# A change to a kernel

A Trainium2 kernel in Tile. Each change is traced through the code before it is run; then its result is given, and at the end why.

## The inputs

From the reference program:

~~~python
D_MODEL = 1024
BATCH = 1
SEQ = 2048
DEPTH = 1
N_ATTN_HEADS = 8
HEAD_DIM = 64
ATTN_WIDTH = N_ATTN_HEADS * HEAD_DIM
DILATED_PATTERNS = ((128, 1), (512, 4), (2048, 16))
SPAN = 128
MAX_DILATION = 16
PAD_MULT = MAX_DILATION * SPAN
LRU_WIDTH = D_MODEL // 2
N_LRU_BLOCKS = 8
LRU_BLOCK = LRU_WIDTH // N_LRU_BLOCKS
CONV_WIDTH = 4
LRU_C = 8.0
MIX_WIDTH = ATTN_WIDTH + LRU_WIDTH
IN_WIDTH = 3 * ATTN_WIDTH + 2 * LRU_WIDTH
D_FF = 4 * D_MODEL
NORM_EPS = 1e-6
kernel_name = "hybrid_dilated_attn_rglru_block"
_drawn_inputs = setup_inputs
def setup_inputs(seed: int = 0) -> dict:
    key = jax.random.key(seed)
    ks = jax.random.split(key, 20)
    f32 = jnp.float32
    def gain(k):
        return 1.0 + 0.05 * jax.random.normal(k, (DEPTH, D_MODEL), f32)
    u = jax.random.uniform(ks[10], (DEPTH, LRU_WIDTH), f32, 0.9, 0.999)
    a0 = u ** (1.0 / LRU_C)
    lru_lambda = jnp.log(a0) - jnp.log1p(-a0)
    return {
        "x": jax.random.normal(ks[0], (BATCH, SEQ, D_MODEL), f32),
        "mix_norm_pre": gain(ks[1]),
        "mix_norm_post": gain(ks[2]),
        "mlp_norm_pre": gain(ks[3]),
        "mlp_norm_post": gain(ks[4]),
        "w_in": jax.random.normal(ks[5], (DEPTH, D_MODEL, IN_WIDTH), f32) * D_MODEL ** -0.5,
        "conv_w": jax.random.normal(ks[6], (DEPTH, CONV_WIDTH, LRU_WIDTH), f32) * CONV_WIDTH ** -0.5,
        "conv_b": 0.01 * jax.random.normal(ks[7], (DEPTH, LRU_WIDTH), f32),
        "w_rgate": jax.random.normal(ks[8], (DEPTH, N_LRU_BLOCKS, LRU_BLOCK, LRU_BLOCK), f32) * LRU_BLOCK ** -0.5,
        "b_rgate": 0.01 * jax.random.normal(ks[9], (DEPTH, LRU_WIDTH), f32),
        "w_igate": jax.random.normal(ks[11], (DEPTH, N_LRU_BLOCKS, LRU_BLOCK, LRU_BLOCK), f32) * LRU_BLOCK ** -0.5,
        "b_igate": 0.01 * jax.random.normal(ks[12], (DEPTH, LRU_WIDTH), f32),
        "lru_lambda": lru_lambda,
        "w_out": jax.random.normal(ks[13], (DEPTH, MIX_WIDTH, D_MODEL), f32) * MIX_WIDTH ** -0.5,
        "w_ff_in": jax.random.normal(ks[14], (DEPTH, D_MODEL, D_FF), f32) * D_MODEL ** -0.5,
        "w_ff_out": jax.random.normal(ks[15], (DEPTH, D_FF, D_MODEL), f32) * D_FF ** -0.5,
    }
def setup_inputs(seed=0):
    import zlib
    import numpy as np
    out = dict(_drawn_inputs(seed))
    spreads = {}
    factors = {'b_rgate': 30.511, 'b_igate': 23.993}
    for name, (base, spread) in spreads.items():
        noise = np.random.default_rng([zlib.crc32(name.encode()), seed]).standard_normal(out[name].shape)
        drawn = base * np.exp(spread * noise) if base else spread * noise
        out[name] = __import__('jax').numpy.asarray(drawn.astype(out[name].dtype))
    for name, factor in factors.items():
        out[name] = (out[name] * factor).astype(out[name].dtype)
    return out
~~~

## The kernel

This version passes the check below. Parts that the changes do not touch are left out, as marked.

~~~python
import collections
import contextlib
import numpy as np
import concourse.bass as bass
import concourse.tile as tile
from concourse import mybir
F32 = mybir.dt.float32
F32R = mybir.dt.float32r
AF = mybir.ActivationFunctionType
ALU = mybir.AluOpType
PSUM = bass.MemoryType.PSUM
DRAM = bass.MemoryType.DRAM
P = 128
S = 2048
D = 1024
KT = D // P
TB = 512
NTB = S // TB
HD = 64
# ... lines 20 to 22 left out
HT = 1024
FT = DFF // P
FC = 2
NC = 4
MR = P // NC
NBH = HT // TB
NQH = HT // P
SQ2PI = 0.7978845608028654
EPS = 1e-6
NEG = -1.0e30
def f32(ap):
    return ap.bitcast(F32)
# ... lines 35 to 38 left out
def split(nc, hi, lo, src, lo_eng=None):
    return (nc.scalar.copy(out=hi, in_=src),
            (lo_eng or nc.vector).tensor_tensor(out=lo, in0=src, in1=f32(hi), op=ALU.subtract))
def rsqrt_mean(nc, pool, ss, k, name, eps, e=None):
# ... lines 43 to 56 left out
    if e is None:
        v.scalar_tensor_tensor(out=r, in0=t, scalar=1.5, in1=r0, op0=ALU.add, op1=ALU.mult)
    else:
        v.tensor_scalar(out=t, in0=t, scalar1=1.5, scalar2=None, op0=ALU.add)
        v.tensor_tensor(out=r, in0=t, in1=r0, op=ALU.mult)
    return r
def sumsq(nc, p, acc, src, name):
    junk = p.tile([P, src.shape[-1]], mybir.dt.bfloat16, tag="junk", bufs=1, name=f"junk_{name}")
    nc.scalar.activation(out=junk, in_=src, func=AF.Square, accum_out=acc)
class Project:
    def __init__(self, tc, p, pa, pl, bank, cst, scr, x, xT, g1, w_in):
        self.tc, self.nc, self.p, self.pa, self.bank, self.cst, self.scr = tc, tc.nc, p, pa, bank, cst, scr
        self.x, self.xT, self.w_in, self.pl, self.norm = x, xT, w_in, pl, {}
        self.h, self.bc, self.lo, self.due = [None] * NBH, [None] * NBH, tc.nc.gpsimd, []
        self.g1 = p.tile([P, KT], F32, tag="g1", name="g1_sb")
        self.g1_d = g1
    def load_w(self, hf, ct, lo_eng=None, px=None):
        nc, p = self.nc, px or self.p
        hi = p.tile([P, KT, P], F32R, tag="wH", bufs=4 if px else 2, name=f"wH{hf}_{ct}")
        lo = p.tile([P, KT, P], F32R, tag="wL", bufs=4 if px else 2, name=f"wL{hf}_{ct}")
        for half in range(2):
# ... lines 78 to 84 stand in the diff
        hi = p.tile([P, KT, P], F32R, tag="wH", bufs=4, name=f"wH0_{ct}")
        lo = p.tile([P, KT, P], F32R, tag="wL", bufs=4, name=f"wL0_{ct}")
        raws = [p.tile([P, KT // 2, P], F32, tag="wraw", bufs=6, name=f"wraw0_{ct}_{i}") for i in range(2)]
        jobs = list(START)
        def weights(k):
            while jobs and jobs[0][0] <= k:
                _, k0, k1 = jobs.pop(0)
                raw = raws[k0 // (KT // 2)][:, k0 % (KT // 2):k0 % (KT // 2) + k1 - k0, :]
                nc.sync.dma_start(out=raw, in_=self.w_in[ct, :, k0:k1, :])
                split(nc, hi[:, k0:k1, :], lo[:, k0:k1, :], raw)
        self.load_x(0, px, weights)
        return hi, lo
    def load_norm(self, tb, px=None):
# ... lines 98 to 101 left out
        ss = p.tile([P, 2, n], F32, tag="ss", bufs=2, name=f"ss{tb}")
        for j in range(n):
            for i in range(parts):
                if px:
                    t = px.tile([P, D], F32, tag="xn", bufs=4, name=f"xn{tb}_{j}")
                else:
                    t = self.pa.tile([P, TB], F32, tag="t512", bufs=3, name=f"xn{tb}_{j}_{i}")
                nc.sync.dma_start(out=t, in_=self.x[tb * TB + j * P:tb * TB + (j + 1) * P, i * w:(i + 1) * w])
                nc.scalar.activation(out=t, in_=t, func=AF.Square, accum_out=ss[:, i, j:j + 1])
        if parts == 2:
            nc.vector.tensor_tensor(out=ss[:, 0, :], in0=ss[:, 0, :], in1=ss[:, 1, :], op=ALU.add)
        self.norm[tb] = rsqrt_mean(nc, p, ss[:, 0, :], n, f"x{tb}", self.cst["eps"], nc.gpsimd if px else None)
# ... lines 114 to 122 stand in the diff
                raw = p.tile([P, TB], F32, tag=f"hL1_{k + SH - KT}", bufs=1, name=f"xr{tb}_{k}")
# ... lines 124 to 142 stand in the diff
        def made(j):
            dg.append((px or self.pa).tile([P, P], F32, tag="dg", bufs=2 if px else 1, name=f"dg{tb}_{j}"))
            nc.vector.tensor_scalar(out=dg[j], in0=self.cst["ident"], scalar1=r[:, j:j + 1], scalar2=None, op0=ALU.mult)
        def spread(j):
            if j == 0:
                pbc.append(self.bank("X", f"pbc{tb}"))
            nc.tensor.matmul(pbc[0][:, j * P:(j + 1) * P], self.cst["ones"], dg[j], start=True, stop=True)
            if j == TB // P - 1:
                nc.scalar.copy(out=bcast, in_=pbc[0])
        for j in range(TB // P):
            if px:
# ... lines 154 to 161 stand in the diff
        pe = self.nc.tensor
        z = self.bank(tag, f"z{hf}_{ct}_{b}")
        for k in range(KT):
            hh, hl = self.h[b][k]
            pe.matmul(z, hi[:, k, :], hh, start=(k == 0), stop=False)
            pe.matmul(z, hi[:, k, :], hl, start=False, stop=False)
            pe.matmul(z, lo[:, k, :], hh, start=False, stop=(k == KT - 1))
            yield z
    def stored(self, kind, hf, pr, b, z):
        nc, p, scr = self.nc, self.p, self.scr
        v, pe = nc.vector, nc.tensor
        n = f"{hf}_{kind}{pr}_{b}"
        cs = slice(b * TB, (b + 1) * TB)
        zn = self.pa.tile([P, TB], F32, tag="t512", bufs=3, name=f"zn{n}")
        if kind == "q":
            v.scalar_tensor_tensor(out=zn, in0=z, scalar=HD ** -0.5, in1=self.bc[b], op0=ALU.mult, op1=ALU.mult)
        else:
            v.tensor_tensor(out=zn, in0=z, in1=self.bc[b], op=ALU.mult)
# ... lines 180 to 190 stand in the diff
            for j in range(TB // P):
# ... lines 192 to 203 stand in the diff
        now = [d for d in self.due if d[0] <= 0]
        self.due = [d for d in self.due if d[0] > 0]
        for _, fn in now:
            fn()
    def stream(self, jobs, between):
        first = {"q": 0, "k": 4, "v": 8, "x": 12, "g": 16}
        jobs = [(int(t[0]), [(t[i], int(t[i + 1])) for i in range(1, len(t), 2)]) for t in jobs.split()]
        tiles = [(hf, kind, i) for hf, ts in jobs for kind, i in ts]
        loaded = {}
        def load():
            if tiles:
                hf, kind, i = tiles.pop(0)
                loaded[hf, kind, i] = self.load_w(hf, first[kind] + i)
        load()
        for hf, ts in jobs:
            for b in range(NBH):
                for kind, i in ts:
                    if b == 0:
                        load()
                    between(hf, kind, i, b)
                    for n, last in enumerate(self.product(hf, first[kind] + i, loaded[hf, kind, i], b)):
                        self.passed()
                        if n < KT - 1:
                            yield
                    if kind in "qkv":
                        self.stored(kind, hf, i, b, last)
                    elif kind == "x":
                        self.convolved(hf, i, b, last, 10)
                    else:
                        self.gated(hf, i, b, last)
                    yield
        while self.due:
            self.passed()
    def recurrent_consts(self, conv_w, conv_b, w_r, b_r, w_i, b_i, lam):
        nc, p = self.nc, self.pl
        v, s, g = nc.vector, nc.scalar, nc.gpsimd
        self.cw = p.tile([P, 4, 4], F32, tag="cw", name="cw")
        nc.gpsimd.dma_start(out=self.cw, in_=conv_w)
        vec = self.vec = {}
        for nm, a in (("cb", conv_b), ("br", b_r), ("bi", b_i), ("lam", lam)):
            vec[nm] = p.tile([P, 4], F32, tag=f"vec_{nm}", name=f"vec_{nm}")
# ... lines 245 to 252 left out
        nl, ab, e, q, q2, hs = [sp[:, i] for i in range(6)]
# ... lines 254 to 266 left out
        self.ncs = p.tile([P, 4], F32, tag="ncs", name="ncs")
        self.pcs = p.tile([P, 4], F32, tag="pcs", name="pcs")
# ... lines 269 to 272 left out
        self.xc, self.open = {}, {}
        self.tail = p.tile([P, 4, 3], F32, tag="tail", name="tail")
        v.memset(self.tail, 0.0)
        self.state = p.tile([P, 4], F32, tag="state", name="state")
        v.memset(self.state, 0.0)
    def begin(self, w, px):
# ... lines 279 to 282 left out
        def followed(c, b, wait):
            self.convolved(0, c, b, z["x", c, b], wait, px)
# ... lines 285 to 295 left out
        self.after(5, first)
        product("x", 0, 1, "P")
        product("g", 0, 1, "P")
        self.after(3, second)
# ... lines 300 to 303 left out
    def convolved(self, hf, c, b, zx, wait, px=None):
        nc, p = self.nc, px if px and c % 2 else self.pl
        v, s = nc.vector, nc.scalar
        n = f"{hf}_{c}_{b}"
# ... lines 308 to 321 stand in the diff
        v, s, pe = nc.vector, nc.scalar, nc.tensor
# ... lines 323 to 353 stand in the diff
        n = f"{hf}_{c}_{b}"
# ... lines 355 to 372 stand in the diff
    nc = tc.nc
    v, s, g, pe = nc.vector, nc.scalar, nc.gpsimd, nc.tensor
    ident = cst["ident"]
    NK = (hf + 1) * HT
    NX = 2 * (hf + 1)
# ... lines 378 to 383 left out
    def transpose_split(blocks, dst_h, dst_l, name):
# ... lines 385 to 387 left out
        split(nc, dst_h, dst_l, t[:, 0:len(blocks) * P])
# ... lines 389 to 395 left out
        tags, bufs, n = (("thA", "tlA"), 1, n) if part == "A" else (("thB", "tlB"), 2, n)
        return [p.tile([P, (8 if hf else n) * P], F32R, tag=t, bufs=bufs, name=f"{t}{hf}") for t in tags]
    def fold(dst, o, pat, **kw):
        t = p.tile([HD, TB], F32, tag="fold", bufs=1, name="fold")
        s.copy(out=t, in_=o[HD:P, :])
        v.tensor_tensor(out=dst, in0=o[0:HD, :].rearrange(pat, **kw), in1=t.rearrange(pat, **kw), op=ALU.add)
    def softmax_rows(st, u, cols, sp, sm, parts, mask, name):
        neg = p.tile([P, len(parts)], F32, tag="neg", bufs=4, name=f"neg{name}")
        for j, (c0, w) in enumerate(parts):
            v.tensor_tensor_reduce(out=sm[:, c0:c0 + w], in0=sp[:, c0:c0 + w], in1=mask[:, mask.shape[-1] - w:],
                                   scale=1.0, scalar=-3.0e38, op0=ALU.add, op1=ALU.max,
# ... lines 407 to 412 left out
        def exps(parts=list(parts)):
            for j, (c0, w) in enumerate(parts):
                s.activation(out=sm[:, c0:c0 + w], in_=sm[:, c0:c0 + w], func=AF.Exp, bias=neg[:, j:j + 1],
                             accum_out=st[:, 1, u, cols[j]:cols[j] + 1])
# ... lines 417 to 423 stand in the diff
        else:
            kh, kl = [p.tile([P, NK], F32R, tag=f"k{x}", bufs=2, name=f"k{x}{n_}") for x in "hl"]
        vb = p.tile([P, NX * NC, P], F32R, tag="vb", bufs=1 + hf, name=f"vb{n_}")
        qa = (pw or p).tile([P, HT], F32R, tag="w" if hf else "qa", bufs=WB if hf else 1, name=f"qa{n_}")
        yield qs, kh, kl, vb, qa
        nc.sync.dma_start(out=f32(qs), in_=f32(scr["q"][hf][pr][u].rearrange("a c t -> c a t")))
        def by_runs():
            for i in range(NBH):
                v.tensor_copy(out=qa[:, i * TB:(i + 1) * TB].rearrange("p (n c m) -> p n c m", c=NC, m=MR), in_=runs(qs)[:, i])
        yield
        for a, t in ((0, kh), (1, kl)):
# ... lines 435 to 446 stand in the diff
        na = pj.tile([P, HT], F32, tag="na", bufs=2, name=f"na{n_}")
        nb = pj.tile([P, HT], F32, tag="nb", bufs=1 + hf, name=f"nb{n_}")
        return st, na, nb
    def values_a(pr):
        n_ = f"{hf}_{pr}"
        va = p.tile([P, NQH + hf, 2 * P], F32R, tag="va", bufs=1, name=f"va{n_}")
        if hf:
            nc.sync.dma_start(out=f32(va[:, 0, :]), in_=f32(scr["v"][0][pr][TB:HT, :].rearrange("(c n m) d -> c m n d", c=NC, m=MR)[:, :, 3]))
        for c in range(NC):
            cs = slice(c * MR, (c + 1) * MR)
            for i in range(NBH):
                t0 = i * TB + c * P
                (g if hf else nc.sync).dma_start(out=f32(va[cs, hf + 4 * i:hf + 4 * i + 4, :]),
                                                 in_=f32(scr["v"][hf][pr][t0:t0 + P, :].rearrange("(n m) d -> m n d", m=MR)))
        return va
    def units(pr):
# ... lines 463 to 466 left out
        def head(u):
            def get(rest=True):
                pair_env()
                if u not in env:
                    env["l", u] = head_loads(pr, u)
                    env[u] = next(env["l", u])
                for _ in env["l", u]:
                    if not rest:
                        break
                else:
                    if "va" not in env:
                        env["va"] = values_a(pr)
                return env[u]
            return get
        def part_a(u, b):
# ... lines 482 to 485 left out
            def scores(b2):
# ... lines 487 to 492 left out
                for j in range(2):
# ... lines 494 to 499 left out
                    dst = sp[:, c0:c0 + w].rearrange("p (n c m) -> p n c m", c=NC, m=MR)
# ... lines 501 to 510 left out
            def turn(b2):
                if "p" not in loc:
                    loc["p"] = probs("A", 8)
                th, tl = loc["p"]
                sm, s0 = loc[b2]
                ts = slice(4 * b2 * P + s0, 4 * (b2 + 1) * P)
                transpose_split([sm[:, i:i + P] for i in range(s0, TB, P)], th[:, ts], tl[:, ts], f"{n_}_{b}_{b2}")
            def values():
                th, tl = loc["p"]
# ... lines 520 to 523 left out
                for i, (kb, c0, c1) in enumerate(keys):
                    j = c0 // (2 * P)
                    dst = o[:, j * P:j * P + c1 - c0]
                    for x in (th, tl):
# ... lines 528 to 533 stand in the diff
            n_ = f"{hf}_{2 * pr + u}"
            row = slice(u * HD, (u + 1) * HD)
            get, loc = head(u), {}
            slots = [(x, i) for x in range(NX) for i in range(2) if x <= 2 * hf + i]
# ... lines 538 to 542 left out
            def scores(i):
                qs, kh, kl, vb, qa = get()
# ... lines 545 to 555 left out
                dst = sp[:, c0:c0 + w].rearrange("p (x m) -> p x m", m=P)
# ... lines 557 to 660 left out
GB = 6
SB = 4
BANKS = {"P": 2, "X": 1, "B": 2, "T": 2, "O": 1}
RINGS = {"A": "PPX", "C": "TTO"}
class Shared:
# ... lines 666 to 668 left out
        return self.px.tile(list(shape), F32, tag="r", bufs=RB, name=name)
    def w(self, name, shape=(P, D)):
        return self.px.tile(list(shape), F32, tag="w", bufs=WB, name=name)
    def pair(self, name, shape):
        return [self.pg.tile(list(shape), F32R, tag=f"f{x}", bufs=GB, name=f"{name}{x}") for x in "HL"]
    def s(self, name, shape, dt=F32):
# ... lines 675 to 681 stand in the diff
        wo[k] = [p.tile([P, D], F32R, tag=f"wo{x}{k}", name=f"wo{x}{hf}_{k}") for x in "HL"]
    for k in order:
        hi, lo = wo[k]
        between()
        with tc.issue_after(cst["load"].ins) if hf else contextlib.nullcontext():
# ... lines 687 to 693 stand in the diff
        self.nc, self.st = nc, p.tile([P, 7], F32, tag="nm", bufs=bufs, name=f"nm_{name}")
        self.first, self.second = self.st[:, 0:1], self.st[:, 1:2]
    def half(self):
        e, st = self.nc.vector, self.st
        e.tensor_scalar(out=st[:, 2:3], in0=self.first, scalar1=1.0 / D, scalar2=EPS, op0=ALU.mult, op1=ALU.add)
        e.tensor_scalar(out=st[:, 3:4], in0=st[:, 2:3], scalar1=-0.5, scalar2=None, op0=ALU.mult)
    def full(self):
        v, st = self.nc.vector, self.st
        ss, c, h, r = self.second, st[:, 4:5], st[:, 5:6], st[:, 6:7]
        self.root = self.nc.scalar.activation(out=c, in_=ss, func=AF.Sqrt, scale=1.0 / D, bias=st[:, 2:3])
        v.tensor_scalar(out=h, in0=ss, scalar1=-0.5 / D, scalar2=st[:, 3:4], op0=ALU.mult, op1=ALU.add)
        v.reciprocal(out=c, in_=c)
        v.scalar_tensor_tensor(out=h, in0=c, scalar=h, in1=c, op0=ALU.mult, op1=ALU.mult)
        v.scalar_tensor_tensor(out=r, in0=h, scalar=1.5, in1=c, op0=ALU.add, op1=ALU.mult)
        return r
def mix_columns(nc, sh, scr, hf, order, t):
    mx = {}
    for g0 in range(0, KT, 4):
        n = f"{hf}_{t}_{g0}"
        hi, lo = sh.pair(f"m{n}", (P, 4, P))
        k0 = order[g0]
# ... lines 715 to 721 left out
        self.nc, self.sh, self.p, self.scr, self.hf, self.wo, self.order, self.x = tc.nc, sh, p, scr, hf, wo, order, x
        self.ahead = self.load(0)
        self.gb = []
        for n, src in (("2", g2), ("3", g3)):
# ... lines 726 to 729 left out
        pe, order = self.nc.tensor, self.order
        o = self.sh.bank("AC"[i], f"m{self.hf}_{t}_{i}")
        ds = slice(i * TB, (i + 1) * TB)
# ... lines 733 to 738 left out
    def load(self, t):
        tt = self.hf * NQH + t
        xt = self.sh.w(f"xt{tt}")
        self.nc.sync.dma_start(out=xt, in_=self.x[tt * P:(tt + 1) * P, :])
        return xt
# ... lines 744 to 748 left out
        half = [slice(i * TB, (i + 1) * TB) for i in range(2)]
# ... lines 750 to 752 left out
        x2 = sh.w(f"x2_{tt}")
# ... lines 754 to 758 left out
        for i, ds in enumerate(half):
# ... lines 760 to 767 left out
        for i, ds in enumerate(half):
# ... lines 769 to 786 left out
        self.nc, self.sh, self.hf, self.H = nc, sh, hf, {}
# ... lines 788 to 793 left out
    def split(self, b, src, cs, e=None):
        return split(self.nc, self.H[b][0][:, :, cs], self.H[b][1][:, :, cs], src[:, :, cs], lo_eng=e)
# ... lines 796 to 798 left out
        th, c = divmod(t, TB // P)
        cs = slice(c * P, (c + 1) * P)
# ... lines 801 to 818 left out
    def sums(self, e, cs):
        (b11, t3), (b21, _) = self.R
        e.tensor_tensor(out=b11[:, :, cs], in0=t3[:, :, cs], in1=b11[:, :, cs], op=ALU.add)
        e.tensor_tensor(out=b21[:, :, cs], in0=b21[:, :, cs], in1=b11[:, :, cs], op=ALU.subtract)
    def late(self, b):
        (t2, _), (t4, b22) = self.R
# ... lines 825 to 841 left out
        raw = []
        f = {}
        def load(f):
            if hf and j < 2:
                return None, None
            t = place[j] if f == 0 and j < 2 else sh.w(f"w1r{n}_{f}", (P, KT, P))
            nc.sync.dma_start(out=t, in_=w1[2 * j + f])
            return t[:, 0:KH], t[:, KH:KT]
# ... lines 850 to 899 left out
        s.copy(out=z11, in_=a)
# ... lines 901 to 904 left out
        s.copy(out=z12, in_=a)
# ... lines 906 to 908 left out
        s.copy(out=z22, in_=a)
# ... lines 910 to 953 left out
    order = ORDER2[hf]
    m_at = {m: i for i, m in enumerate(order)}
    left, right = slice(0, TB), slice(TB, D)
    def factors(m, j):
        parts = load(m, j)
        for hi, lo in parts:
            split_there(nc, hi, lo)
        return [*parts[0], *parts[1]]
    def load(m, j):
        n = f"{hf}_{m}_{j}"
        at = j if hf else (m_at[m] * NJ + j) % 4
        parts = []
        for x, src in (("a", scr["a"][hf][j][:, SCR[m]]),
                       ("b", scr["w2"][j][:, plain[m]] if m in plain else scr["b"][j][:, SCR_B[m]])):
            if at < GB // 2:
                hi, lo = sh.pair(f"{x}{n}", (P, TB))
            elif at < (GB + SB // 2) // 2:
                hi, lo = [sh.s(f"{x}{n}{y}", (P, TB), F32R) for y in "HL"]
            else:
                hi, lo = [p.tile([P, TB], F32R, tag="e", bufs=4 * NJ - 2 * GB - SB, name=f"{x}{n}{y}") for y in "HL"]
            with tc.issue_after(cst["load"].ins) if "load" in cst else contextlib.nullcontext():
                cst["load"] = nc.sync.dma_start(out=f32(lo), in_=src)
            parts.append((hi, lo))
        return parts
# ... lines 978 to 984 left out
        lo, hi = y[t], y[n4 + t]
        dst = {1: lo[:, left], 2: lo[:, left], 6: hi[:, left], 4: hi[:, left], 7: hi[:, right], 5: hi[:, right],
               3: lo[:, right]}[m]
# ... lines 988 to 992 left out
        g4b.append(p.tile([P, D], F32, tag="g4b", name=f"g4b{hf}"))
# ... lines 994 to 996 left out
        x2 = sh.w(f"x2e{tt}")
# ... lines 998 to 1020 left out
        for ds in (left, right):
# ... lines 1022 to 1027 left out
        x2 = load_x2(tt)
# ... lines 1029 to 1037 left out
        for ds in (left, right):
# ... lines 1039 to 1043 left out
        made, jobs = {}, []
# ... lines 1045 to 1121 left out
def interleave(units, rest, begin, gaps, pause=0):
    ends = []
# ... lines 1124 to 1133 left out
    for pr in range(NP):
        parts, ending, load = units(pr)
# ... lines 1136 to 1139 left out
    for _ in range(8):
# ... lines 1141 to 1145 left out
    for k, (_, turn, values, ending) in enumerate(todo):
# ... lines 1147 to 1183 left out
NJ = FT // 2
KH = KT // 2
ORDER2 = (1, 6, 5, 3, 2, 7, 4), (1, 2, 6, 7, 5, 4, 3)
START = ((0, 0, 2), (1, 2, 4), (3, 4, 8))
def trunk(tc, x, xT, g1, g2, g3, g4, w_in, conv_w, conv_b, w_r, b_r, w_i, b_i, lam, w_out, w1, w2,
# ... lines 1189 to 1191 left out
    def sb(name, side):
        return tc.tile_pool(name=name, bufs=1, side=side, reuse_waits="tile")
    def pp(name, side):
        return tc.tile_pool(name=name, bufs=1, side=side, space=PSUM, reuse_waits="tile")
    order = [4, 5, 6, 7, 0, 1, 2, 3]
    with (
        tc.tile_pool(name="cst", bufs=1, side="left") as c,
        tc.tile_pool(name="scr", bufs=1, space=DRAM) as d,
    ):
        cst = {}
        cst["ident"] = c.tile([P, P], F32, name="ident")
        nc.gpsimd.dma_start(out=cst["ident"], in_=ident_d)
        cst["sel"] = c.tile([P, NC + MR], F32, name="sel")
        nc.gpsimd.dma_start(out=cst["sel"], in_=sel_d)
        cst["ones"] = c.tile([P, P], F32, name="ones")
        nc.vector.memset(cst["ones"], 1.0)
        cst["eps"] = c.tile([P, 1], F32, name="eps")
# ... lines 1209 to 1213 left out
        scr = {
# ... lines 1215 to 1218 left out
            "mix": [d.tile([KT, P, HT], F32, name=f"smix{hf}") for hf in range(2)],
            "x2": [d.tile([P, D], F32, name=f"sx2{i}") for i in range(S // P)],
            "a": [[d.tile([P, 7, TB], F32, name=f"sa{hf}_{j}") for j in range(NJ)] for hf in range(2)],
            "b": [d.tile([P, 4, TB], F32, name=f"sb{j}") for j in range(NJ)],
            "w2": [d.tile([P, 3, TB], F32, name=f"sw2{j}") for j in range(NJ)],
            "f": {(j, m): d.tile([2, P, TB], F32, name=f"sf{j}_{m}") for j in AHEAD for m in AHEAD[j]},
            "wout": [d.tile([P, D], F32, name=f"swo{k}") for k in range(KT)],
        }
        per = contextlib.ExitStack()
        banks = per.enter_context(pp("banks", "left"))
        turn = collections.Counter()
        def bank(tag, name):
            if tag in RINGS:
                turn[tag] += 1
# ... lines 1233 to 1240 stand in the diff
            lst = contextlib.ExitStack()
            pl = lst.enter_context(sb("lru", "left"))
            pj = Project(tc, p1, p1a, pl, bank, cst, scr, x, xT, g1, w_in)
            pj.recurrent_consts(conv_w, conv_b, w_r, b_r, w_i, b_i, lam)
            xst = contextlib.ExitStack()
            px = xst.enter_context(sb("x0", "right"))
            w = {12: pj.load_start(12, px)}
            w[16] = pj.load_w(0, 16, nc.vector, px)
            w[13] = pj.load_w(0, 13, nc.vector, px)
            pj.load_norm(0, px)
            w[17] = pj.load_w(0, 17, nc.gpsimd, px)
            pj.load_x(1, px)
            pj.load_norm(1, px)
            with tc.manual_schedule(engines={mybir.EngineType.PE}):
                pj.begin(w, px)
            pj.load_norm(2, px)
            pj.load_norm(3, px)
            copies = [(scr["wout"][k], w_out[k]) for k in order]
            for j in range(NJ):
                copies += [(scr["w2"][j][:, 0], w2[2 * j][:, 0:TB]),
                           (scr["w2"][j][:, 1:3], w2[2 * j + 1].rearrange("p (a d) -> p a d", a=2))]
            def between(hf, kind, i, b):
                if (hf, kind, i, b) in NEWX:
# ... lines 1264 to 1291 stand in the diff
        sh.px = per.enter_context(sb("px", "left"))
        def half(hf, wo, mx):
            with contextlib.ExitStack() as st:
                F = Factors(nc, sh, hf, st.enter_context(sb(f"hA{hf}", "left")))
                h2 = {}
                po = st.enter_context(sb(f"op{hf}", "left"))
                with contextlib.nullcontext():
                    place = [po.tile([P, 4, TB], F32, name="place1")] if hf else [
                        po.tile([P, KT, P], F32, name=f"place0_{j}") for j in range(2)]
                    op = OutProj(tc, sh, po, scr, hf, wo, order, x, g2, g3)
                    def columns(t):
                        F.columns(cst["ident"], t, h2.pop(t))
                    for t in range(NQH):
# ... lines 1305 to 1313 left out
                    F.tiles(st.enter_context(sb(f"hB{hf}", "right")), F.LATE)
# ... lines 1315 to 1322 left out
                    made = F.done
                    for step in (1, "T2", 0, "T4", 1, "T1", 0, 1, "B22"):
                        with tc.issue_after(made[0].ins), tc.issue_after(made[1].ins):
                            if step in F.LATE:
                                made = F.late(step)
                            else:
                                next(pairs[step])
                                made = made if hf else sh.made
                end = mlp_in_rest(pairs)
                next(end)
            return end
        def run_all(steps):
            for _ in steps:
                pass
        with per, tc.manual_schedule(engines={mybir.EngineType.PE}):
            end = half(0, wo, ready)
            with sb("y0", "left") as p:
                rest = mlp_out(tc, sh, p, cst, scr, 0, w2, g4, out)
# ... lines 1341 to 1347 stand in the diff
                run_all(rest)
                with tc.issue_after(cst["load"].ins):
                    ready = [mix_columns(nc, sh, scr, 1, order, t) for t in range(2)]
            end = half(1, wo, ready)
            with sb("y1", "left") as p:
                rest = mlp_out(tc, sh, p, cst, scr, 1, w2, g4, out)
                next(rest)
# ... lines 1355 to 1365 stand in the diff
    run = np.arange(P).reshape(MR, NC).T.reshape(-1)
    dist = run[:, None] + P - np.concatenate([run, run + P])[None, :]
    mask_a = np.where((dist >= 0) & (dist <= P), 0.0, NEG).astype(np.float32)
    dist = np.arange(P)[:, None] + 3 * P - np.arange(4 * P)[None, :]
    mult = ((dist >= 0) & (dist <= P)) * 1 + ((dist >= 0) & (dist % 4 == 0))
# ... lines 1371 to 1373 left out
    return np.eye(P, dtype=np.float32), sel, mask_a, mask_b
def _layout(inp):
    a = {k: np.asarray(t) for k, t in inp.items()}
    col = lambda t, n: t.reshape(n, P).T
    blk = lambda t: t.reshape(4, 2, HD, HD).transpose(1, 2, 0, 3)
# ... lines 1379 to 1396 left out
    arrays, args = {}, []
# ... lines 1398 to 1406 left out
~~~

## The check

Each version is built for the chip and then run in the instruction-level simulator with its race detector on. The run must end, and the outputs must be finite and agree with the reference within bounds. A version can fail by a data race, a semaphore race, a deadlock, NaN or inf, wrong values, a read of memory that it has not written, or a refusal by the build. The simulator fills memory that was never written with NaN and refuses most reads of bytes that still belong to an earlier tile. Tile gives a tile its slot at its first write; tiles of one tag take their slots in the order in which the code first writes them, while other ready work may be reordered; a deadlock over slots is found when the kernel is built.

## Change 1, to the kernel above

~~~diff
--- before.py
+++ after.py
@@ -78,7 +78,11 @@
             k0 = half * (KT // 2)
             raw = (px or self.pa).tile([P, KT // 2, P], F32, tag="wraw", bufs=6 if px else 2, name=f"wraw{hf}_{ct}_{half}")
             nc.sync.dma_start(out=raw, in_=self.w_in[ct, :, k0:k0 + KT // 2, :])
-            split(nc, hi[:, k0:k0 + KT // 2, :], lo[:, k0:k0 + KT // 2, :], raw, lo_eng=lo_eng or self.lo)
+            args = hi[:, k0:k0 + KT // 2, :], lo[:, k0:k0 + KT // 2, :], raw, lo_eng or self.lo
+            if px:
+                split(nc, *args)
+            else:
+                self.split_later(8 + 2 * half, *args)
         return hi, lo
     def load_start(self, ct, px):
         nc, p = self.nc, px
@@ -114,9 +118,10 @@
     def load_x(self, tb, px=None, also=None):
         nc, p = self.nc, self.p
         cs = slice(tb * TB, (tb + 1) * TB)
-        row = []
+        row = self.h[tb % NBH] = []
         b = tb % NBH
-        for k in range(KT):
+        raws = {}
+        def load(k):
             if k < KT - SH:
                 raw = p.tile([P, TB], F32, tag=f"hL{b}_{k + SH}", bufs=1, name=f"xr{tb}_{k}")
             elif px and not b:
@@ -124,19 +129,30 @@
             elif px:
                 raw = px.tile([P, TB], F32, tag="xl", bufs=2, name=f"xr{tb}_{k}")
             else:
-                raw = self.pa.tile([P, TB], F32, tag="wraw", bufs=2, name=f"xr{tb}_{k}")
+                raw = self.pa.tile([P, TB], F32, tag="t512", bufs=3, name=f"xr{tb}_{k}")
             nc.sync.dma_start(out=raw, in_=self.xT[k, :, cs])
-            if tb == 0 and k == 0:
-                nc.sync.dma_start(out=self.g1, in_=self.g1_d)
+            raws[k] = raw
+        def upper(k):
             hi = p.tile([P, TB], F32R, tag="hH", bufs=2 * KT, name=f"hH{tb}_{k}")
             lo = p.tile([P, TB], F32R, tag=f"hL{b}_{k}", bufs=1, name=f"hL{tb}_{k}")
-            nc.scalar.activation(out=hi, in_=raw, func=AF.Identity, scale=self.g1[:, k:k + 1])
-            nc.vector.scalar_tensor_tensor(out=lo, in0=raw, scalar=self.g1[:, k:k + 1], in1=f32(hi),
+            nc.scalar.activation(out=hi, in_=raws[k], func=AF.Identity, scale=self.g1[:, k:k + 1])
+            row.append((hi, lo))
+        def lower(k):
+            hi, lo = row[k]
+            nc.vector.scalar_tensor_tensor(out=lo, in0=raws[k], scalar=self.g1[:, k:k + 1], in1=f32(hi),
                                            op0=ALU.mult, op1=ALU.subtract)
-            row.append((hi, lo))
-            if also:
-                also(k)
-        self.h[tb % NBH] = row
+        for k in range(KT):
+            if px:
+                load(k)
+                if tb == 0 and k == 0:
+                    nc.sync.dma_start(out=self.g1, in_=self.g1_d)
+                upper(k)
+                lower(k)
+                if also:
+                    also(k)
+            else:
+                for n, fn in ((k // 2 if k < KT - SH else 6, load), (5 + k, upper), (6 + k, lower)):
+                    self.after(n, lambda k=k, fn=fn: fn(k))
     def spread_norm(self, tb, px=None):
         nc, r, dg, pbc = self.nc, self.norm[tb], [], []
         bcast = self.p.tile([P, TB], F32, tag="bc", bufs=2, name=f"bc{tb}")
@@ -154,8 +170,8 @@
                 made(j)
                 spread(j)
             else:
-                self.after(4 + 3 * j, lambda j=j: made(j))
-                self.after(6 + 3 * j, lambda j=j: spread(j))
+                self.after(8 + j, lambda j=j: made(j))
+                self.after(9 + j, lambda j=j: spread(j))
         self.bc[tb % NBH] = bcast
     def product(self, hf, ct, w, b, tag="P"):
         hi, lo = w
@@ -180,11 +196,13 @@
         if kind != "v":
             zh = self.pa.tile([P, TB], F32R, tag="zh", bufs=1, name=f"zh{n}")
             zl = self.pa.tile([P, TB], F32R, tag="zl", bufs=1, name=f"zl{n}")
-            self.cst["pool"] = split(nc, zh, zl, zn, lo_eng=self.lo)[1]
             dst = scr[kind][hf][pr]
-            for u in range(2):
-                nc.sync.dma_start(out=f32(dst[u, 0, :, cs]), in_=f32(zh[u * HD:(u + 1) * HD, :]))
-                nc.sync.dma_start(out=f32(dst[u, 1, :, cs]), in_=f32(zl[u * HD:(u + 1) * HD, :]))
+            def store(a, t):
+                for u in range(2):
+                    nc.sync.dma_start(out=f32(dst[u, a, :, cs]), in_=f32(t[u * HD:(u + 1) * HD, :]))
+            self.split_later(1, zh, zl, zn, self.lo)
+            self.after(2, lambda: store(0, zh))
+            self.after(4, lambda: store(1, zl))
             return
         def turned():
             pt = self.bank("X", f"vt{n}")
@@ -192,12 +210,15 @@
                 pe.transpose(pt[:, j * P:(j + 1) * P], zn[:, j * P:(j + 1) * P], self.cst["ident"])
             ptv = pt.rearrange("p (n h c) -> p n h c", h=2, c=HD)
             vs = self.pa.tile([P, TB // P, 2, 2, HD], F32R, tag="vst", bufs=1, name=f"vs{n}")
-            split(nc, vs[:, :, :, 0, :], vs[:, :, :, 1, :], ptv)
-            nc.sync.dma_start(out=f32(scr["v"][hf][pr][cs, :].rearrange("(n p) c -> p n c", p=P)),
-                              in_=f32(vs.rearrange("p n u a c -> p n (u a c)")))
-        self.after(4, turned)
+            self.split_later(1, vs[:, :, :, 0, :], vs[:, :, :, 1, :], ptv)
+            self.after(4, lambda: nc.sync.dma_start(out=f32(scr["v"][hf][pr][cs, :].rearrange("(n p) c -> p n c", p=P)),
+                                                    in_=f32(vs.rearrange("p n u a c -> p n (u a c)"))))
+        self.after(5, turned)
     def after(self, n, fn):
         self.due.append([n, fn])
+    def split_later(self, n, hi, lo, src, lo_eng=None):
+        self.after(n, lambda: self.nc.scalar.copy(out=hi, in_=src))
+        self.after(n + 1, lambda: (lo_eng or self.nc.vector).tensor_tensor(out=lo, in0=src, in1=f32(hi), op=ALU.subtract))
     def passed(self):
         for d in self.due:
             d[0] -= 1
@@ -308,14 +329,22 @@
         xr = p.tile([P, TB + 3], F32, tag="xr", bufs=1, name=f"xr{n}")
         s.copy(out=xr[:, 0:3], in_=self.tail[:, c, :])
         v.tensor_tensor(out=in_time(xr[:, 3:TB + 3]), in0=by_residue(zx), in1=by_residue(self.bc[b]), op=ALU.mult)
-        s.copy(out=self.tail[:, c, :], in_=xr[:, TB:TB + 3])
         xc = p.tile([P, TB], F32, tag="xc", bufs=2 if p is self.pl else 1, name=f"xc{n}")
-        s.activation(out=xc, in_=xr[:, 3:TB + 3], func=AF.Identity, scale=self.cw[:, c, 3:4],
-                     bias=self.vec["cb"][:, c:c + 1])
-        for t in (2, 1, 0):
-            v.scalar_tensor_tensor(out=xc, in0=xr[:, t:t + TB], scalar=self.cw[:, c, t:t + 1], in1=xc,
-                                   op0=ALU.mult, op1=ALU.add)
         self.xc[c, b], self.open[hf, c, b] = xc, None
+        def taps():
+            s.copy(out=self.tail[:, c, :], in_=xr[:, TB:TB + 3])
+            s.activation(out=xc, in_=xr[:, 3:TB + 3], func=AF.Identity, scale=self.cw[:, c, 3:4],
+                         bias=self.vec["cb"][:, c:c + 1])
+        def sums():
+            for t in (2, 1, 0):
+                v.scalar_tensor_tensor(out=xc, in0=xr[:, t:t + TB], scalar=self.cw[:, c, t:t + 1], in1=xc,
+                                       op0=ALU.mult, op1=ALU.add)
+        if px:
+            taps()
+            sums()
+        else:
+            self.after(1, taps)
+            self.after(3, sums)
         self.after(wait, lambda: self.opened(hf, c, b, p, px))
     def opened(self, hf, c, b, p, px):
         nc, vec, xc = self.nc, self.vec, self.xc[c, b]
@@ -323,31 +352,37 @@
         n = f"{hf}_{c}_{b}"
         pr = self.bank("X", f"pr{n}")
         pe.matmul(pr, self.bd["r"][:, c, :], xc, start=True, stop=True)
-        r = p.tile([P, TB], F32, tag="lr", bufs=1, name=f"r{n}")
-        s.activation(out=r, in_=pr, func=AF.Tanh, scale=0.5, bias=vec["br"][:, c:c + 1])
-        def rest():
+        r, i, th, a2 = [p.tile([P, TB], F32, tag=t, bufs=1, name=f"{t}{n}") for t in ("lr", "li", "lt", "la")]
+        def gate_r():
+            s.activation(out=r, in_=pr, func=AF.Tanh, scale=0.5, bias=vec["br"][:, c:c + 1])
+        def gate_i():
             pi = self.bank("O" if px else "X", f"pi{n}")
             pe.matmul(pi, self.bd["i"][:, c, :], xc, start=True, stop=True)
-            i = p.tile([P, TB], F32, tag="li", bufs=1, name=f"i{n}")
-            s.activation(out=i, in_=pi, func=AF.Tanh, scale=0.5, bias=vec["bi"][:, c:c + 1])
-            th = p.tile([P, TB], F32, tag="lt", bufs=1, name=f"th{n}")
-            s.activation(out=th, in_=r, func=AF.Tanh, scale=self.pcs[:, c:c + 1], bias=self.pcs[:, c:c + 1])
-            s.activation(out=r, in_=r, func=AF.Exp, scale=self.ncs[:, c:c + 1], bias=self.ncs[:, c:c + 1])
-            a2 = p.tile([P, TB], F32, tag="la", bufs=1, name=f"a2{n}")
-            s.activation(out=a2, in_=r, func=AF.Square)
+            acts = [
+                lambda: s.activation(out=i, in_=pi, func=AF.Tanh, scale=0.5, bias=vec["bi"][:, c:c + 1]),
+                lambda: s.activation(out=th, in_=r, func=AF.Tanh, scale=self.pcs[:, c:c + 1], bias=self.pcs[:, c:c + 1]),
+                lambda: s.activation(out=r, in_=r, func=AF.Exp, scale=self.ncs[:, c:c + 1], bias=self.ncs[:, c:c + 1]),
+                lambda: s.activation(out=a2, in_=r, func=AF.Square)]
+            for fn in acts[1:] + acts[:1] if not px else acts:
+                fn()
+        def weight():
             v.scalar_tensor_tensor(out=th, in0=a2, scalar=1.0, in1=th, op0=ALU.add, op1=ALU.mult)
+            v.scalar_tensor_tensor(out=i, in0=i, scalar=1.0, in1=xc, op0=ALU.add, op1=ALU.mult)
+        def root():
             s.activation(out=th, in_=th, func=AF.Sqrt, scale=0.25)
-            v.scalar_tensor_tensor(out=i, in0=i, scalar=1.0, in1=xc, op0=ALU.add, op1=ALU.mult)
+        def state():
             v.tensor_tensor(out=i, in0=i, in1=th, op=ALU.mult)
             v.tensor_tensor_scan(out=xc, data0=r, data1=i, initial=self.state[:, c:c + 1], op0=ALU.mult, op1=ALU.add)
             v.tensor_copy(out=self.state[:, c:c + 1], in_=xc[:, TB - 1:TB])
             ends = self.open.pop((hf, c, b))
             if ends:
                 ends()
-        if px:
-            rest()
-        else:
-            self.after(4, rest)
+        gate_r()
+        for wait, fn in ((2, gate_i), (4, weight), (5, root), (7, state)):
+            if px:
+                fn()
+            else:
+                self.after(wait, fn)
     def gated(self, hf, c, b, zg, px=None):
         nc, p, xc = self.nc, px if px and c % 2 else self.pl, self.xc[c, b]
         v, s = nc.vector, nc.scalar
@@ -355,18 +390,24 @@
         gr = p.tile([P, TB], F32, tag="gr", bufs=1, name=f"gr{n}")
         v.tensor_tensor(out=gr, in0=zg, in1=self.bc[b], op=ALU.mult)
         ge = p.tile([P, TB], F32, tag="ge", bufs=1, name=f"ge{n}")
-        s.activation(out=ge, in_=gr, func=AF.Square)
-        v.scalar_tensor_tensor(out=ge, in0=ge, scalar=1.0 / 0.044715, in1=gr, op0=ALU.add, op1=ALU.mult)
-        s.activation(out=ge, in_=ge, func=AF.Tanh, scale=SQ2PI * 0.044715)
-        v.scalar_tensor_tensor(out=ge, in0=ge, scalar=1.0, in1=gr, op0=ALU.add, op1=ALU.mult)
+        steps = [
+            lambda: s.activation(out=ge, in_=gr, func=AF.Square),
+            lambda: v.scalar_tensor_tensor(out=ge, in0=ge, scalar=1.0 / 0.044715, in1=gr, op0=ALU.add, op1=ALU.mult),
+            lambda: s.activation(out=ge, in_=ge, func=AF.Tanh, scale=SQ2PI * 0.044715),
+            lambda: v.scalar_tensor_tensor(out=ge, in0=ge, scalar=1.0, in1=gr, op0=ALU.add, op1=ALU.mult)]
+        for wait, fn in zip((1, 2, 3, 5), steps):
+            if px:
+                fn()
+            else:
+                self.after(wait, fn)
         def ends():
             v.scalar_tensor_tensor(out=by_residue(ge), in0=by_residue(ge), scalar=0.5, in1=in_time(xc), op0=ALU.mult,
                                    op1=ALU.mult)
             nc.gpsimd.dma_start(out=scr_cols(self.scr["mix"][hf][4 + c], b), in_=ge)
-        if (hf, c, b) in self.open:
+        if (hf, c, b) in self.open and px:
             self.open[hf, c, b] = ends
         else:
-            self.after(5, ends)
+            self.after(6, ends)
 def scr_cols(t, b):
     return t[:, b * TB:(b + 1) * TB]
 def attention(tc, p, bank, cst, scr, hf, mask_a_d, mask_b_d, pj, pw=None, px=None):
@@ -417,7 +458,6 @@
         return exps
     def head_loads(pr, u):
         n_ = f"{hf}_{2 * pr + u}"
-        ud = slice(u * P, (u + 1) * P)
         qs = pw.tile([P, HT], F32R, tag="w", bufs=WB, name=f"qs{n_}") if hf else p.tile([P, HT], F32R, tag="qs", bufs=2, name=f"qs{n_}")
         if px:
             kh, kl = [px.tile([P, NK], F32R, tag="r", bufs=4, name=f"k{x}{n_}") for x in "hl"]
@@ -435,12 +475,15 @@
             for x in range(hf + 1):
                 nc.sync.dma_start(out=f32(t[:, x * HT:(x + 1) * HT]), in_=f32(twice(scr["k"][x][pr][u, a])))
                 yield
-        for x in range(hf + 1):
-            if x:
-                yield
-            nc.sync.dma_start(out=f32(vb[:, x * NQH:(x + 1) * NQH, :]),
-                              in_=f32(scr["v"][x][pr].rearrange("(g p) d -> p g d", p=P)[:, :, ud]))
+        for x in range(hf):
+            load_vb(pr, u, x, vb)
+            yield
+        if hf:
+            load_vb(pr, u, 1, vb)
         by_runs()
+    def load_vb(pr, u, x, vb):
+        nc.sync.dma_start(out=f32(vb[:, x * NQH:(x + 1) * NQH, :]),
+                          in_=f32(scr["v"][x][pr].rearrange("(g p) d -> p g d", p=P)[:, :, u * P:(u + 1) * P]))
     def pair_loads(pr):
         n_ = f"{hf}_{pr}"
         st = {k: pj.tile([P, 2, 2, NQH], F32, tag=f"st{k}", bufs=2, name=f"st{k}{n_}") for k in "AB"}
@@ -528,6 +571,8 @@
                         pe.matmul(dst, env["va"][:, kb + hf, ud], x[:, c0:c1], start=(i == 0 and x is th),
                                   stop=(i == len(keys) - 1 and x is tl))
                 fold(runs(env["na"])[row, b], o, "p (n c m) -> p n c m", c=NC, m=MR)
+                if hf == 0 and b == 0:
+                    load_vb(pr, u, 0, get()[3])
             return [lambda i=i: scores(i) for i in range(2)], [lambda i=i: turn(i) for i in range(2)], values
         held = {}
         def part_b(u, c):
@@ -675,7 +720,7 @@
         return self.pg.tile(list(shape), dt, tag="s", bufs=SB, name=name)
 def split_there(nc, hi, lo, lo_eng=None):
     split(nc, hi, lo, f32(lo), lo_eng)
-def load_w_out(tc, p, w_out, hf, order, cst, between):
+def load_w_out(tc, p, w_out, hf, order, cst, between, later=None):
     nc = tc.nc
     wo = {}
     for k in reversed(order):
@@ -687,7 +732,10 @@
             nc.sync.dma_start(out=f32(lo), in_=w_out[k])
         for i in range(2):
             ds = slice(i * TB, (i + 1) * TB)
-            split_there(nc, hi[:, ds], lo[:, ds])
+            if later:
+                later(8 + 3 * i, hi[:, ds], lo[:, ds], f32(lo[:, ds]))
+            else:
+                split_there(nc, hi[:, ds], lo[:, ds])
     return wo
 class Norm:
     def __init__(self, nc, p, name, bufs=4):
@@ -1233,8 +1281,8 @@
                 tag = RINGS[tag][turn[tag] % 3 - 1]
             return banks.tile([P, TB], F32, tag=tag, bufs=BANKS[tag], name=name)
         wst = contextlib.ExitStack()
-        def load_wo(hf, between=lambda: None):
-            return load_w_out(tc, wst.enter_context(sb(f"wo{hf}", "right")), scr["wout"], hf, order, cst, between)
+        def load_wo(hf, between, later=None):
+            return load_w_out(tc, wst.enter_context(sb(f"wo{hf}", "right")), scr["wout"], hf, order, cst, between, later)
         with contextlib.ExitStack() as st:
             p1a = st.enter_context(sb("p1a", "left"))
             p1 = st.enter_context(sb("p1", "left"))
@@ -1264,28 +1312,26 @@
                     n = NEWX[hf, kind, i, b]
                     pj.load_x(n)
                     pj.spread_norm(n)
-                if "pool" not in cst:
-                    return
-                with tc.issue_after(cst["pool"].ins):
-                    for dst, src in copies[:1 if len(copies) > 2 * NJ else 2]:
-                        nc.gpsimd.dma_start(out=dst, in_=src)
-                del copies[:1 if len(copies) > 2 * NJ else 2]
+                if copies and (hf or kind == "q" and i > 0 or "pool" in cst):
+                    cst["pool"] = True
+                    nc.gpsimd.dma_start(out=copies[0][0], in_=copies[0][1])
+                    del copies[0]
             place = {"S": ("B", "B"), "pT": ("T", "T"), "o": ("O", "T")}
-            with tc.manual_schedule(engines={mybir.EngineType.PE}):
+            with tc.manual_schedule(engines=ORDERED):
                 steps = pj.stream(JOBS, between)
-                for _ in range(8 * AHEADJOBS):
-                    next(steps)
+                def run(n):
+                    for _ in range(n):
+                        next(steps, None)
+                run(8 * AHEADJOBS)
                 xst.close()
                 with sb("at0", "right") as pa:
                     interleave(attention(tc, pa, lambda k, n: bank(place[k][0], n), cst, scr, 0, mask_a, mask_b, pa), steps,
                                16, (1, 1, 1, 3, 4, 3), 10)
-                for _ in range(REST):
-                    next(steps)
                 pg = per.enter_context(sb("g2", "right"))
                 sh = Shared(pg, bank)
                 lst.close()
-                wo = load_wo(0)
                 pj.lo = nc.vector
+                wo = load_wo(0, lambda: run(12), pj.split_later)
                 for _ in steps:
                     pass
             ready = [mix_columns(nc, sh, scr, 0, order, t) for t in range(2)]
@@ -1341,7 +1387,7 @@
                 next(rest)
                 run_all(end)
                 with sb("at1", "right") as pa:
-                    with tc.manual_schedule(engines={mybir.EngineType.Activation, mybir.EngineType.DVE, mybir.EngineType.SP}):
+                    with tc.manual_schedule(engines=ORDERED - {mybir.EngineType.PE}):
                         interleave(attention(tc, pa, lambda k, n: bank(place[k][1], n), cst, scr, 1, mask_a, mask_b, p,
                                              sh.px, sh.px), rest, FIRSTFILL, (2, 2, 2, 2, 1, 1))
                 wo = load_wo(1, lambda: [next(rest, None) for _ in range(4)])
@@ -1355,11 +1401,11 @@
                 run_all(end)
                 run_all(rest)
 SH = 2
-JOBS = ("0q0 0k0 0v0 0x2 0g2 0q1 0k1 0v1 0q2 0k2 0v2 0x3 0q3 0g3 0k3v3 1x0q0 1g0 1k0 1x1 1v0 1g1 1x2 1g2 1x3 1g3 "
+JOBS = ("0q0 0k0 0v0 0x2 0g2 0q1 0k1 0v1 0q2 0k2 0v2 0x3 0q3 0g3 0k3 0v3 1x0 1q0 1g0 1k0 1x1 1v0 1g1 1x2 1g2 1x3 1g3 "
         "1q1 1k1 1v1 1q2 1k2 1v2 1q3 1k3 1v3")
-NEWX = {(0, "k", 3, 1): 2, (1, "x", 0, 0): 3}
+NEWX = {(0, "v", 3, 1): 2, (1, "x", 0, 0): 3}
 AHEADJOBS = 10
-REST = 0
+ORDERED = {getattr(mybir.EngineType, e) for e in ("PE", "Activation", "DVE", "SP")}
 def _by_residue(t):
     return t.reshape(NTB, P, NC, -1).transpose(0, 2, 1, 3).reshape(t.shape)
 def _constants():
~~~

### Trace

1. The diff in order.
 - `load_w`: outside `px`, the split of tags "wH"/"wL" moves from immediate to `split_later(8 + 2 * half, ...)`.
 - `load_x`: `row` is published empty; DMA, `upper` and `lower` become deferred without `px`; two raws move from "wraw" to "t512".
 - `spread_norm`: delays become 8+j and 9+j.
 - `stored`, `turned`: split and stores are deferred ("zh", "zl", "vst", bank "X").
 - `split_later` is new: a copy at n, a subtract at n+1.
 - `convolved`, `opened`, `gated`: steps deferred outside `px` ("xr", "xc", "lr", "li", "lt", "la", "ge").
 - `head_loads`, `load_vb`, `part_a`: the half-0 "vb" load moves behind A's `fold`.
 - `load_w_out`/`load_wo`: optional `later`.
 - `between`, `JOBS`, `NEWX`, `ORDERED`: one copy per call, job order, manual order on PE, ACT, DVE, SP.

2. Clock of the deferrals. `passed` does `d[0] -= 1` on every entry, then runs those with `d[0] <= 0`. An entry queued with n runs at the n-th later pass (0 and 1 both at the next). `stream` calls `self.passed()` once per value yielded by `product`, after that k's three matmuls. A product is KT = 8 passes; a one-tile job, with NBH = 2, is 16.

3. `load_w` for a middle tile. `load()` is called at b == 0 of a job for the following job's tile, so its splits land at passes 8, 9 (half 0) and 10, 11 (half 1). The consuming job begins at pass 16. The "wraw" tiles, bufs=2, are read by pass 11, before the next load at 16. "wH" and "wL" have two buffers, and the tile written at pass 8 replaces one whose job has ended. Middle tiles close on 11 < 16.

4. `load_w` for the first tile. Does the first tile get the same sixteen passes? The generator starts with
 `load()`
 `for hf, ts in jobs:`
 and the first job is "0q0". The bare `load()` pops (0, "q", 0) and calls `self.load_w(hf, first[kind] + i)`, with no `px`, so `args` goes to `self.split_later(8 + 2 * half, *args)`. No pass follows. Then b = 0: `load()` takes (0, "k", 0), again only queueing; `between(...)` runs no pass; and `self.product(0, 0, loaded[0, "q", 0], 0)` starts.

5. That product by hand. k=0: `pe.matmul(z, hi[:, k, :], hh, start=(k == 0), stop=False)` reads `hi[:, 0, :]` with zero passes done. Pass 1. k=1 reads `hi[:, 1, :]`, pass 2. k=4 is read after four passes. k=7 is read after seven, then pass 8. Only at pass 8 does `self.nc.scalar.copy(out=hi, in_=src)` first write `hi[:, 0:4, :]`; `lo[:, 0:4, :]` comes at pass 9, `hi[:, 4:8, :]` at 10, `lo[:, 4:8, :]` at 11. All eight k of b=0 therefore read `hi` and `lo` ahead of any write in program order.

6. Could someone else write those bytes? Each `load_w` call makes new tiles `wH0_0`, `wL0_0`. The weights of `begin` are ct 12, 16, 13, 17, made in `px`, and `load_start` makes `wH0_{ct}` for 12 only. Entries left in `due` by `begin` cannot advance the new ones. Could scheduling put the copy first? The copy comes later in code order, so it is a write after the read, and PE order is manual. The stream body between the first `load()` and the product is printed in full. The suspicion stands: the first sub-tile matmul reads a tile that nothing has written.

7. `load_x(2)`, at (0, "v", 3, 1). Counting from there, `upper(k)` runs at 5+k and `lower(k)` at 6+k; 1x0 b=0 reads `self.h[0][k]` after 8+k passes. For k=0: 6 ≤ 8; k=7: 13 ≤ 15. Raw k in "hL0_{k+2}" is last read at 6+k, and `lo` k+2 is written at 8+k. "t512": xr 6 and 7 load at pass 6, and are read by 13; tb=3's pair, from pass 8, loads at 14. `bc` is written at pass 12 and read after 16. This closes.

8. `stored`. Copy at 1 and subtract at 2, "zh" store at 2, "zl" store at 4; the next stored product is at least 8 passes away. For "v", `turned` at 5 queues the copy at 6, subtract at 7 and store at 9. The following job's `zn` goes to another of three slots, and "vst" is next written no sooner than pass 14. These close.

9. `opened`. With wait 10 in `convolved`, taps at 1 and 3 precede it. Then `gate_i` is at 12, weight at 14, root at 15, state at 17. `gated` ends at 6 after its own product: for "0x2 0g2", x b=0 ends at pass 8, state at 25; g b=0 ends at 24, `ends` at 30. 25 < 30, so `xc` holds the state. In "1x0 1q0 1g0" the gap is larger. Closed.

10. `load_vb` in A. For hf == 0 the load follows `fold` at b == 0, through `get()[3]`, which is `vb`. Whether B's first `values` comes later depends on part of `interleave` and `part_b` that is left out; nothing printed contradicts it.

11. Weighing. Steps 4 and 5 are met on every schedule, at the first product of the stream, before attention or any output. The rest closes or is undecided. The simulator fills unwritten memory with NaN, but the fault arises at the read itself: `wH0_0` has no written bytes when the PE reads it. The expected failure is a read of never-written memory, with NaN as the next most likely label.

Verdict before the run: it reads memory that it has not written, or goes out of bounds (chance of passing: 4 in 100).

### Result

The version read memory that it had not written, or went out of bounds.

~~~text
RuntimeError: Attempt to read data for sbuf tensor wH0_0_879 (id: 166) accessed memory that's uninitialized
~~~

## Trying a fix

Steps 4 and 5 already found this fault: `wH0_0` in the message is the tile of the bare `load()`, with 879 its suffix and 166 its id. The first split needs to precede the first product. Likewise, `load_w_out` may queue splits after `steps` has ended; a final drain must run them.

~~~diff
--- before.py
+++ after.py
@@ -71,5 +71,5 @@
         self.g1 = p.tile([P, KT], F32, tag="g1", name="g1_sb")
         self.g1_d = g1
-    def load_w(self, hf, ct, lo_eng=None, px=None):
+    def load_w(self, hf, ct, lo_eng=None, px=None, now=False):
         nc, p = self.nc, px or self.p
         hi = p.tile([P, KT, P], F32R, tag="wH", bufs=4 if px else 2, name=f"wH{hf}_{ct}")
@@ -80,5 +80,5 @@
             nc.sync.dma_start(out=raw, in_=self.w_in[ct, :, k0:k0 + KT // 2, :])
             args = hi[:, k0:k0 + KT // 2, :], lo[:, k0:k0 + KT // 2, :], raw, lo_eng or self.lo
-            if px:
+            if px or now:
                 split(nc, *args)
             else:
@@ -235,5 +235,5 @@
             if tiles:
                 hf, kind, i = tiles.pop(0)
-                loaded[hf, kind, i] = self.load_w(hf, first[kind] + i)
+                loaded[hf, kind, i] = self.load_w(hf, first[kind] + i, now=not loaded)
         load()
         for hf, ts in jobs:
@@ -1335,4 +1335,6 @@
                 for _ in steps:
                     pass
+                while pj.due:
+                    pj.passed()
             ready = [mix_columns(nc, sh, scr, 0, order, t) for t in range(2)]
         sh.px = per.enter_context(sb("px", "left"))
~~~

`loaded` is empty only at the first call, so only that tile is split at once, before its matmuls and before the next "wraw" loads. Later tiles keep their passes. The added drain does nothing if the stream has already emptied `due`. No tile or buffer is added. The remaining risk is a second fault hidden behind this one, such as the order of the "vb" load or of the delayed "v" stores against attention, which rests on left-out lines. Chance of passing: 70 in 100.

The patched version passed the check.

The pass confirms that the read of unwritten memory is gone; the patched version was not run on a chip. The immediate split cures the fault and gives up the deferral for the first tile alone. The `pj.due` drain was a guess: whether `steps` can end before `load_w_out` queues its last splits rests on left-out lines of `interleave`. No run tested the drain alone, so it is unproven.

## Why change 1 failed

Tile takes its dependencies from code order, so the bytes that an instruction reads must be written by an instruction that stands before it there; a write that stands later is made to wait for the read. The check refuses most reads of bytes never written, this matmul's read of its weights among them. Before the change, `load_w` split at once, so even the bare `load()` left finished weights for the first product.

A chip would be harmed, by the code (not run): the matmuls are issued before the writes, so PE would multiply whatever bytes lie in the slot.

The trace in hindsight. The trace's forecast was right, and steps 4 to 6 decided it. The counts of steps 3 and 5 hold: 8, 9, 10 and 11 for the four writes, and sixteen passes for a middle tile.

Step 10 left the moved "vb" load open because it rested on left-out lines of `interleave` and `part_b`. The patched version keeps that load and the delays of steps 7 to 9, and the check passed with them. Step 11 held NaN as a second label; the run stopped at the uninitialised read itself. No second fault showed in the check, so the risk that the try's forecast named did not come about there.

To carry over. When a producer is deferred by a count of loop steps, count the steps available to the first item as well as to a middle one: a prefetch issued just before the loop may have none before its consumer reads it.
